# A change to a kernel

A Trainium2 kernel in raw Bass. Each change is traced through the code before it is run; then its result is given, and at the end why.

## The inputs

From the reference program:

~~~python
D_MODEL = 2048
BATCH = 1
SEQ = 256
DEPTH = 1
HEAD_DIM = 64
N_Q_HEADS = 16
N_KV_HEADS = 4
ATTN_WIDTH = N_Q_HEADS * HEAD_DIM
KV_WIDTH = N_KV_HEADS * HEAD_DIM
WINDOW = 128
BLOCK = 128
RWKV_HEAD = 64
N_RWKV_HEADS = 16
RWKV_WIDTH = N_RWKV_HEADS * RWKV_HEAD
DECAY_LORA = 64
AAA_LORA = 64
MV_LORA = 32
GATE_LORA = 160
RWKV_GN_EPS = 64e-5
ATTN_COLS = ATTN_WIDTH + 2 * KV_WIDTH
SHIFT_WIDTH = 3 * RWKV_WIDTH + DECAY_LORA + AAA_LORA + GATE_LORA
IN_WIDTH = ATTN_COLS + SHIFT_WIDTH + 2 * D_MODEL
N_GROUPS = 4
EXPERTS_PER_GROUP = 8
N_EXPERTS = N_GROUPS * EXPERTS_PER_GROUP
TOP_K = 2
EXPERT_HIDDEN = D_MODEL // 4
MOE_BLOCK = 128
NORM_EPS = 1e-5
kernel_name = "hybrid_swa_rwkv7_hmoe"
~~~

The reference program's inputs, by name, type and shape:

~~~text
x: float32 [1, 256, 2048]
attn_norm_w: float32 [1, 2048]
w_in: float32 [1, 2048, 8992]
shift_mix: float32 [1, 3360]
attn_sinks: float32 [1, 16]
rwkv_w0: float32 [1, 1024]
rwkv_w_up: float32 [1, 64, 1024]
rwkv_a0: float32 [1, 1024]
rwkv_a_up: float32 [1, 64, 1024]
rwkv_g_up: float32 [1, 160, 1024]
rwkv_k_k: float32 [1, 1024]
rwkv_k_a: float32 [1, 1024]
rwkv_r_k: float32 [1, 16, 64]
rwkv_ln_w: float32 [1, 1024]
rwkv_ln_b: float32 [1, 1024]
vres_down: float32 [0, 2048, 32]
vres_mix: float32 [0, 32]
vres_up: float32 [0, 32, 1024]
vres_v0: float32 [0, 1024]
w_branch_a: float32 [1, 1024, 2048]
w_branch_b: float32 [1, 1024, 2048]
w_out: float32 [1, 2048, 2048]
ffn_norm_w: float32 [1, 2048]
router_group_w: float32 [1, 2048, 4]
router_group_b: float32 [1, 4]
router_expert_w: float32 [1, 2048, 32]
router_expert_b: float32 [1, 32]
expert_w_gate: float32 [1, 32, 2048, 512]
expert_w_up: float32 [1, 32, 2048, 512]
expert_w_down: float32 [1, 32, 512, 2048]
final_norm_w: float32 [2048]
~~~

## The kernel

This version passes the check below. Parts that the changes do not touch are left out, as marked.

~~~python
import concourse.bass as bass
from concourse import mybir
from contextlib import ExitStack
F32 = mybir.dt.float32
F32R = mybir.dt.float32r
I32 = mybir.dt.int32
ALU = mybir.AluOpType
ACT = mybir.ActivationFunctionType
AX = mybir.AxisListType
P = 128
TOK = 256
TT = TOK // P
D = 2048
KT = D // P
HD = 64
QH, KVH = 16, 4
RW = 1024
RCT = RW // P
HALVES = 2
HJ = RCT // HALVES
LORA = 64
GLORA = 160
NEXP, NGRP, EPG = 32, 4, 8
HID = 512
GE = 4
CAP = 32
GROUPS = NEXP // GE
ATTN_W, KV_W = QH * HD, KVH * HD
Z0 = ATTN_W + 2 * KV_W
LORA0 = Z0 + 3 * RW
LORA_W = 2 * LORA + GLORA
GA0 = LORA0 + LORA_W
GB0 = GA0 + D
NORM_EPS = 1e-5
GN_EPS = 64e-5
DECAY_C = -0.6065306597126334
BIG = 1e30
SLOT = 4096
RING = 4
LAG = 3
VEC_ROWS = (("anorm", 16), ("mix", 27), ("k_k", 8), ("k_a", 8), ("r_k", 8), ("a0", 8),
            ("ln_w", 8), ("ln_b", 8))
VEC = {}
# ... lines 44 to 47 left out
NVEC = _at
CONST_COLS = (("ident", 128), ("tri", 256), ("upper", 128), ("ones", 128), ("blk", 128), ("mU", 64), ("mUi", 64),
              ("lvlT", 384), ("m1L", 64), ("eye", 64), ("dist", 256), ("iota", 32))
CC = {}
# ... lines 52 to 55 left out
NCONST = _at
# ... lines 57 to 63 left out
    def put(name, a):
        out[:, CC[name]:CC[name] + a.shape[1]] = a
# ... lines 66 to 81 left out
    def __init__(self, sem):
        self.sem, self.n, self.base = sem, 0, 0
    def on(self, ins):
        ins.then_inc(self.sem, 1)
        self.n += 1
    def last(self, eng):
        eng.wait_ge(self.sem, self.base + self.n)
    def enter(self, i, per):
        self.start, self.per = self.n, per
        self.base, self.n = self.start + i * per, 0
    def leave(self, count):
        assert self.n == self.per, (self.n, self.per)
        self.base, self.n = 0, self.start + count * self.per
def hybrid_layer(nc, a, out):
    with ExitStack() as ctx:
        def sb(name, shape, dt=F32):
            return ctx.enter_context(nc.sbuf_tensor(name, shape, dt))
        sems = {}
        def S(name):
            if name not in sems:
                sems[name] = ctx.enter_context(nc.semaphore(name))
            return sems[name]
        ring = sb("ring", [P, RING, SLOT])
# ... lines 105 to 110 left out
        sink = sb("sink", [P, QH])
        nsm = sb("nsm", [P, 8])
        rstd = sb("rstd", [P, 6])
        amax = sb("amax", [P, 8])
        aes = sb("aes", [P, 8])
        asum = sb("asum", [P, 8])
        pend = sb("pend", [P, 16])
        gn = sb("gn", [P, 3, 16])
        flag = sb("flag", [1, 1], I32)
        rbias = sb("rbias", [P, 36])
        rs = sb("rs", [P, 1280])
        ps = ctx.enter_context(nc.psum_tensor("ps", [P, 8, 512], F32))
        with ExitStack() as early:
            def over(name, shape, dt=F32R):
                return early.enter_context(nc.sbuf_tensor(name, shape, dt))
            over("below", [P, 15104], F32)
            w3 = [over(f"w_{x}", [P, 3, 1024]) for x in ("hi", "lo")]
            w1 = [over(f"w4_{x}", [P, 1, 1024]) for x in ("hi", "lo")]
            over("between", [P, 1024], F32)
            h_hi, h_lo = (over(f"h_{x}", [P, KT, TOK]) for x in ("hi", "lo"))
        arena = sb("arena", [P, 17152 + 15360])
        def C(name, n=None, at=0):
            w = dict(CONST_COLS)[name]
            return cst[:, CC[name] + at:CC[name] + at + (n or w)]
        def vec(name, i=0, n=1):
            if name == "fnorm":
                return fnorm[:, i:i + n]
            return vecT[:, VEC[name] + i:VEC[name] + i + n]
        def A(at, n):
            return arena[:, at:at + n]
        def rep(ap, n):
            return ap.unsqueeze(2).to_broadcast([ap.shape[0], ap.shape[1], n])
        def tile16(ap):
            return ap.unsqueeze(1).to_broadcast([P, 16, 64])
        HT, ZB, LZ0, LW0, AT0, T0 = 0, 4096, 10240, 11008, 15104, 17152
# ... lines 146 to 149 left out
        attnT = A(AT0, 2048).rearrange("p (c t) -> p c t", c=8)
        yT = zT[:, 16:24, :]
        def U(i, n=1):
            return A(T0 + 1024 * i, 1024 * n)
        x_sb = U(4, 4).rearrange("p (a d) -> p a d", a=TT)
        xn = U(0, 4).rearrange("p (a d) -> p a d", a=TT)
        junk = U(0, 4).rearrange("p (a d) -> p a d", a=TT)
        probs = U(0, 2).rearrange("p (h k) -> p h k", h=8)
        probsT = U(2, 2).rearrange("p (b h q) -> p b h q", b=2, h=8)
        qT = U(4, 2).rearrange("p (c t) -> p c t", c=8)
        kTa = A(T0 + 6144, 512).rearrange("p (c t) -> p c t", c=2)
        vA = A(T0 + 6656, 512).rearrange("p (a c) -> p a c", a=TT)
        mg = U(0, 4).rearrange("p (a d) -> p a d", a=TT)
        mT = U(8, 4).rearrange("p (k t) -> p k t", k=KT)
        gates = [[A(LW0 + 1024 * (2 * b + g), 1024).rearrange("p (a n) -> p a n", a=TT) for g in range(2)] for b in range(2)]
        hfn = A(HT, 4096).rearrange("p (a d) -> p a d", a=TT)
        fout = hfn
        hfT = mT
        rw = A(T0 + 12288, 576).rearrange("p (k n) -> p k n", k=KT)
        junk2 = A(ZB, 4096).rearrange("p (a d) -> p a d", a=TT)
        XS = A(4096, 2048).rearrange("p (k s) -> p k s", k=KT)
        YS = A(6144, 2048)
        SG = A(8192, 512)
        HIDB = A(8704, 512)
        HIDT = A(9216, 512).rearrange("p (k s) -> p k s", k=4)
        OH = A(9728, 256)
        OHW = A(9984, 256)
        CTB = A(10240, 256)
        FW = A(10496, 2048)
        fSG, fHID, fHT = A(4096, 1024), A(5120, 1024), A(6144, 1024)
        gtmp = rs[:, 0:1024].rearrange("p (b n) -> p b n", b=2)
        gate_d = nc.dram_tensor("gate_spill", [P, TT, 2 * D], F32, kind="Internal").ap()
        w_in = a["w_in"][0]
        block = ctx.enter_context(nc.Block())
        def cols(c0, half, w):
            return w_in[:, c0:c0 + w].rearrange("(k p) n -> p k n", p=P)[:, 8 * half:8 * half + 8, :]
        def slot(n, w=512):
            return ring[:, n % RING, 0:8 * w].rearrange("p (k n) -> p k n", k=8)
        def pieces(b):
            return [(w1[x][:, 0, :] if b == 3 else w3[x][:, b, :]) for x in range(2)]
        def hf(x, k, t0=0, n=TOK):
            return (h_hi, h_lo)[x][:, k, t0:t0 + n]
        PRODUCTS = ((0, 0), (0, 1), (1, 0))
        UZ, UQ = 48, 24
        def z_piece(x):
            c, q = x // 4, x % 4
            return NZ + c, slot(NZ + c)[:, :, 128 * q:128 * q + 128]
        def q_piece(x):
            c, q = NQ + x // 4, x % 4
            if x < 16:
                return c, slot(c).rearrange("p k (a j n) -> p k a j n", a=2, j=4)[:, :, :, q, :], \
                    lambda o: o.rearrange("p (k a n) -> p k a n", k=8, a=2)
            if q < 2:
                return c, slot(c)[:, :, 128 * q:128 * q + 128], lambda o: o.rearrange("p (k n) -> p k n", k=8)
            return c, slot(c)[:, 4 * (q - 2):4 * (q - 2) + 4, KV_W:2 * KV_W], \
                lambda o: o.rearrange("p (k n) -> p k n", k=4)
        def q_buffer(x):
            return x % 3, 4 + UZ + x - 2 if x >= 3 else 4 + UZ - 4 + x + 1
        NZ = 2
        NQ = NZ + 12
        NG = NQ + 6
        NM = NG + 16
        NO = NM + 8
        NE = NO + 8
        PER_G = 24
        @block.sync
        def _(sp):
            def load(n, dst, src, turn=0, per=0):
                if per or n >= RING:
                    sp.wait_ge(S("chunk_used"), turn * per + (n - RING + 1))
                sp.dma_start(dst, src).then_inc(S(f"slot_full{n % RING}"), 16)
            for h in range(2):
                load(h, slot(h, LORA_W), cols(LORA0, h, LORA_W))
            zc = w_in.rearrange("(k p) n -> p k n", p=P)
            for c in range(4):
                load(NZ + c, slot(NZ + c), cols(Z0 + 512 * (c // 2), c % 2, 512))
            with sp.Fori(1, 3) as i:
                for c in range(4):
# ... lines 228 to 243 left out
            with sp.Fori(0, GROUPS) as g:
                first = sp.snap(g * GE)
                for c in range(16):
                    n = NE + c
                    k = c // 2
                    sp.wait_ge(S("chunk_used"), g * PER_G + (n - RING + 1))
                    dst = ring[:, n % RING, :].rearrange("p (j n) -> p j n", j=GE)
                    src = (eu if c % 2 else eg)[:, bass.ds(first, GE), 2 * HID * k:2 * HID * (k + 1)]
                    sp.dma_start(dst, src).then_inc(S(f"slot_full{n % RING}"), 16)
                for c in range(8):
                    n = NE + 16 + c
                    kh, nh = divmod(c, 2)
                    sp.wait_ge(S("chunk_used"), g * PER_G + (n - RING + 1))
                    src = ed[:, bass.ds(first, GE), kh, 1024 * nh:1024 * nh + 1024]
                    sp.dma_start(ring[:, n % RING, :].rearrange("p (j n) -> p j n", j=GE), src)\
                        .then_inc(S(f"slot_full{n % RING}"), 16)
            sp.wait_ge(S("flag_set"), 1)
            over = sp.value_load(flag[0:1, 0:1], min_val=0, max_val=1)
            with sp.If(over > 0):
                sp.wait_ge(S("chunk_used"), NE + PER_G * GROUPS)
                with sp.Fori(0, NEXP) as e:
                    sp.wait_ge(S("fb_dn_ps"), e * 2 + 1)
                    for s in range(4):
                        w = (eg if s < 2 else eu)[:, bass.ds(e, 1), SLOT * (s % 2):SLOT * (s % 2) + SLOT]
                        sp.dma_start(ring[:, s, :], w.rearrange("p e n -> p (e n)")).then_inc(S("fb_up_in"), 16)
                    sp.wait_ge(S("fb_up_used"), e + 1)
                    for s in range(2):
# ... lines 271 to 278 left out
        @block.gpsimd
        def _(pool):
            pool.memset(vrow[:, :], 0.0).then_inc(S("vrow_zero"), 1)
            pool.wait_ge(S("const_in"), 16)
            for hh in range(HALVES):
                pool.wait_ge(S("lt_done"), hh + 1)
                for lv in range(1, 6):
                    if lv > 1:
                        pool.wait_ge(S("v1_ps"), 10 * hh + 2 * (lv - 1))
                    pool.tensor_tensor(U(6).rearrange("p (g x) -> p g x", g=16),
                                       U(8).rearrange("p (g x) -> p g x", g=16),
                                       tile16(C("lvlT", 64, 64 * lv)), ALU.mult).then_inc(S("ltm_done"), 1)
        @block.tensor
        def _(pe):
            mm = nc.tensor.matmul
            def full(n, turn=0, per=0):
                pe.wait_ge(S(f"slot_full{n % RING}"), turn * (16 * per // RING) + 16 * (n // RING + 1))
            def tp(o, i):
                return nc.tensor.transpose(o, i, C("ident")[0:i.shape[0], 0:i.shape[0]])
            def transposes(src, ev):
                for g in range(8):
                    t, kq = divmod(g, 4)
                    for q in range(4):
                        k = 4 * kq + q
                        last = tp(ps[:, g, 128 * q:128 * q + 128], src[:, t, 128 * k:128 * k + 128])
                    last.then_inc(S(ev), 1)
# ... lines 305 to 313 left out
            for t, m in enumerate((128, 128, 32)):
                for k in range(KT):
                    last = mm(ps[0:m, 4 + t, 0:TOK], slot(k // 8, LORA_W)[:, k % 8, 128 * t:128 * t + m], hT[:, k, :],
                              start=k == 0, stop=k == KT - 1)
                    if t == 2 and k % 8 == 7:
                        last.then_inc(S("chunk_used"), 1)
                if t < 2:
                    last.then_inc(S("z_ps"), 1)
            def unit(buf, out, ks, start, stop):
                hi, lo = pieces(buf)
                for n, k in enumerate(ks):
                    for p, (w, x) in enumerate(PRODUCTS):
                        last = mm(out, (hi, lo)[w][:, 128 * n:128 * n + 128], hf(x, k),
                                  start=start and n == 0 and p == 0, stop=stop and n == 7 and p == 2)
                return last
# ... lines 329 to 337 left out
            for x in range(UQ):
# ... lines 339 to 342 left out
                if x == 16:
                    pe.wait_ge(S("qkv_done"), 4)
                pe.wait_ge(S("w_lo"), UZ + x + 1)
                buf = q_buffer(x)[0]
                if b < 2 or c < 2:
# ... lines 348 to 358 left out
            def gate_half():
# ... lines 360 to 368 left out
                if t:
                    last.then_inc(S("chunk_used"), 1)
                elif h:
                    last.then_inc(S("gate_ps"), 1)
# ... lines 373 to 401 left out
            def blk(ap, hp, ci, j, w=64):
                o = w * (8 * hp + 4 * ci + j)
                return ap[:, o:o + w]
# ... lines 405 to 408 left out
            for hh in range(HALVES):
                AR = U(0, 2).rearrange("p (j w t) -> p j w t", j=HJ, w=2)
                BT = U(2).rearrange("p (j t) -> p j t", j=HJ)
                KTT = U(3).rearrange("p (j t) -> p j t", j=HJ)
                MVA = U(4, 2)
                UA = U(12, 2)
# ... lines 415 to 453 left out
                def tk(ap, c):
                    return ap[:, 64 * c:64 * c + 64]
# ... lines 456 to 531 left out
                def nU(hp, ci, j):
                    return blk(UA, hp, ci, j, 128)[:, 0:64]
                def nA(hp, ci, j):
                    return blk(UA, hp, ci, j, 128)[:, 64:128]
# ... lines 536 to 557 left out
                def state(c, hp, j):
                    s = U(14)[:, 0:256] if c == 1 else U(6)[:, 256 * (c - 2):256 * (c - 2) + 256]
                    return s[64 * hp:64 * hp + 64, 64 * j:64 * j + 64]
# ... lines 561 to 585 left out
                for j in range(HJ):
                    o = ps[:, 4 + j // 2, 256 * (j % 2):256 * (j % 2) + 256]
                    mm(o, g1w[:, hc + 128 * j:hc + 128 * j + 128], lz[:, 1, :], start=True, stop=False)
                    last = mm(o, g2w[0:32, hc + 128 * j:hc + 128 * j + 128], lz[0:32, 2, :], start=False, stop=True)
                last.then_inc(S("gt_ps"), 1)
                pe.wait_ge(S("yn_done"), hh + 1)
                for j in range(HJ):
                    for ci in range(2):
                        last = tp(ps[:, j // 2, 256 * (j % 2) + 128 * ci:256 * (j % 2) + 128 * ci + 128],
                                  U(4)[:, 512 * ci + 128 * j:512 * ci + 128 * j + 128])
                last.then_inc(S("ynt_ps"), 1)
            assert gate_part[0] == 32
            pe.wait_ge(S("y_done"), HALVES)
            with pe.Fori(0, 2) as i:
                for b in range(2):
                    for g in range(2):
                        n = NM + 2 * b + g
                        full(n, i, 4)
                        pe.wait_ge(S(("m1_done", "m2_done")[g]), i * 2 + (b + 1))
                        for t in range(TT):
                            for k in range(8):
                                last = mm(ps[:, 2 * g + t, :], (attnT, yT)[g][:, k, 128 * t:128 * t + 128],
                                          slot(n)[:, k, :], start=k == 0, stop=k == 7)
                        last.then_inc(S("chunk_used"), 1)
            pe.wait_ge(S("mg_done"), 4)
            transposes(mg, "mtr_ps")
            pe.wait_ge(S("mtr_done"), 8)
            for c in range(8):
                nb, h = divmod(c, 2)
                full(NO + c)
                for t in range(TT):
                    for k in range(8):
                        last = mm(ps[:, 2 * nb + t, :], mT[:, 8 * h + k, 128 * t:128 * t + 128], slot(NO + c)[:, k, :],
                                  start=h == 0 and k == 0, stop=h == 1 and k == 7)
                last.then_inc(S("chunk_used"), 1)
            pe.wait_ge(S("hfn_done"), 2)
            transposes(hfn, "ft_ps")
            pe.wait_ge(S("hft_done"), 8)
            pe.wait_ge(S("rw_in"), 32)
            for t in range(TT):
                for k in range(KT):
                    last = mm(ps[:, t, 0:36], hfT[:, k, 128 * t:128 * t + 128], rw[:, k, :], start=k == 0, stop=k == KT - 1)
            last.then_inc(S("lg_ps"), 1)
            pe.wait_ge(S("picks"), 1)
            AM = rs[:, 0:64].rearrange("p (a e) -> p a e", a=TT)
            mm(ps[:, 2, 0:32], C("upper"), AM[:, 0, :], start=True, stop=True)
            mm(ps[:, 3, 0:32], C("upper"), AM[:, 1, :], start=True, stop=False)
# ... lines 633 to 636 left out
            def gather(q, b_free):
                pe.wait_ge(S(f"b{q % 2}_free"), b_free)
                for k in range(4):
                    for t in range(TT):
                        last = mm(ps[:, 6 + q % 2, 128 * k:128 * k + 128],
                                  hfn[:, t, 512 * q + 128 * k:512 * q + 128 * k + 128], OH[:, 128 * t:128 * t + 128],
                                  start=t == 0, stop=t == 1)
                last.then_inc(S(f"b{q % 2}_full"), 1)
# ... lines 645 to 647 left out
            with pe.Fori(0, GROUPS) as g:
# ... lines 649 to 651 left out
                for c in range(16):
# ... lines 653 to 655 left out
                    for kk in range(2):
                        k = 2 * (c // 2) + kk
                        for j in range(GE):
                            last = mm(ps[32 * j:32 * j + 32, c % 2, :], XS[:, k, 32 * j:32 * j + 32], w[:, j, kk, :],
                                      start=k == 0, stop=k == KT - 1, tile_position=(0, 32 * j))
                    last.then_inc(S("chunk_used"), 1)
                    if c == 3:
                        for t in range(TT):
# ... lines 664 to 671 left out
                for c in range(8):
# ... lines 673 to 676 left out
                    for nb in range(2):
                        for j in range(GE):
                            last = mm(ps[32 * j:32 * j + 32, 2 + 2 * nh + nb, :], HIDT[:, kh, 32 * j:32 * j + 32],
                                      w[:, j, 512 * nb:512 * nb + 512], start=kh == 0, stop=kh == 3,
                                      tile_position=(0, 32 * j))
                    last.then_inc(S("chunk_used"), 1)
                    if c == 1:
                        pe.wait_ge(S("oh_done"), g + 2)
# ... lines 685 to 722 left out
        def _(act):
# ... lines 724 to 729 left out
            act.wait_ge(S("vrow_zero"), 1)
            def rows(name, src, at=0, n=None):
                r = VEC[name] + at
                act.dma_start(vrow[r:r + n, 0:src.shape[-1]], src).then_inc(S("vec_in"), 16)
            rows("anorm", a["attn_norm_w"][0].rearrange("(k p) -> k p", p=P), n=16)
            act.dma_start(fnorm[:, :], a["ffn_norm_w"][0].rearrange("(p k) -> p k", p=P)).then_inc(S("vec_in"), 16)
# ... lines 736 to 752 left out
            def squares(src, dst, ev):
                for t in range(TT):
                    f(dst[:, t, :], src[:, t, :], ACT.Square, accum_out=rstd[:, t:t + 1]).then_inc(S(ev), 1)
# ... lines 756 to 766 left out
            with act.Fori(0, 3) as i:
                def z_out(e):
                    c = 4 * (e // 8) + e % 4
                    act.wait_ge(S("w_used"), i * 16 + (4 + e + 1))
                    f(zT[:, bass.ds(i * 8 + c, 1), :].rearrange("p a t -> p (a t)"), ps[:, c, 0:TOK], ACT.Copy,
                      scale=omm[:, bass.ds(i * 8 + 3 + c, 1)]).then_inc(S("za_done"), 1)
                for x in range(16):
                    n, src = z_piece(x)
                    if x % 4 == 0:
                        act.wait_ge(S(f"slot_full{n % RING}"), i * 16 + 16 * (n // RING + 1))
                    act.wait_ge(S("w_used"), i * 16 + (x + 1))
                    f(pieces(x % 4)[0].rearrange("p (k n) -> p k n", k=8), src, ACT.Copy).then_inc(S("w_hi"), 1)
                    if (x - LAG) % 8 >= 4 and x >= LAG:
                        z_out(x - LAG)
# ... lines 781 to 786 left out
            def qkv_out(e):
                c = 4 * (e // 8) + e % 4
                act.wait_ge(S("w_used"), 4 + UZ + (e if c < 10 else UQ - 1) + 1)
                if c < 8:
                    f(qT[:, c, :], ps[:, c, 0:TOK], ACT.Copy, scale=HD ** -0.5).then_inc(S("qkv_done"), 1)
                elif c < 10:
                    f(kTa[:, c - 8, :], ps[:, c - 8, 0:TOK], ACT.Copy).then_inc(S("qkv_done"), 1)
                else:
                    f(vA[:, c - 10, :], ps[:, c - 8, 0:KV_W], ACT.Copy).then_inc(S("qkv_done"), 1)
            for x in range(UQ + LAG):
                if x < UQ:
                    n, src, shape = q_piece(x)
                    if x % 4 == 0:
                        act.wait_ge(S(f"slot_full{n % RING}"), 16 * (n // RING + 1))
                    buf, used = q_buffer(x)
                    act.wait_ge(S("w_used"), used)
                    f(shape(pieces(buf)[0]), src, ACT.Copy).then_inc(S("w_hi"), 1)
                if x >= LAG and (x - LAG) % 8 >= 4:
                    qkv_out(x - LAG)
            gate_tile = [0]
            def gate_out():
                q = gate_tile[0]
                gate_tile[0] += 1
                b, t = divmod(q, 2)
                act.wait_ge(*((S("chunk_used"), NG + 2 * b + 2) if t else (S("gate_ps"), b + 1)))
                if q >= 2:
                    act.wait_ge(S(f"gate_stored{t}"), 16 * b)
                f(gtmp[:, t, :], ps[:, 7, :], ACT.Sigmoid).then_inc(S("gate_out"), 1)
                act.wait_ge(S("gate_out"), q + 1)
                act.dma_start(gate_d[:, t, 512 * b:512 * b + 512], gtmp[:, t, :]).then_inc(S(f"gate_stored{t}"), 16)
            for u in range(4):
                n, hg = divmod(u, 2)
# ... lines 819 to 823 left out
                for kb in range(n + 1):
                    f(probsT[:, kb, :, :], ps[:, 4 - 2 * kb:6 - 2 * kb, :].rearrange("p b (h q) -> p (b h) q", h=4),
                      ACT.Copy).then_inc(S("pt_done"), 1)
                act.wait_ge(S("pv_ps"), u + 1)
                f(attnT[:, 4 * hg:4 * hg + 4, 128 * n:128 * n + 128], ps[:, 0, :].rearrange("p (c q) -> p c q", c=4),
                  ACT.Copy).then_inc(S("pv_done"), 1)
                gate_out()
            for hh in range(HALVES):
# ... lines 832 to 850 left out
                def byhead(dst, banks, ev):
                    f(dst, ps[:, banks:banks + 2, :].rearrange("p b (j h x) -> p (b j) h x", j=4, h=2), ACT.Copy)\
                        .then_inc(S(ev), 1)
                def blocks(ap, w):
                    return ap.rearrange("p (h g x) -> p g h x", h=2, g=8, x=w)
# ... lines 856 to 866 left out
                f(U(4, 2).rearrange("p (g x) -> p g x", g=16)[:, :, 0:64],
                  ps[:, 2:4, :].rearrange("p b (g x) -> p (b g) x", g=8), ACT.Copy).then_inc(S("mv_done"), 1)
                for lv in range(1, 6):
                    for hp in range(2):
                        act.wait_ge(S("v1_ps"), 10 * hh + 2 * (lv - 1) + hp + 1)
                        if lv > 1:
                            act.wait_ge(S("wt_ps"), 10 * hh + 2 * (lv - 2) + hp + 1)
                        f(U(14)[:, 512 * hp:512 * hp + 512], ps[:, hp, :], ACT.Copy).then_inc(S("v1_done"), 1)
                    if lv == 4:
                        gate_out()
# ... lines 877 to 879 left out
                act.wait_ge(S("y0_ps"), hh + 1)
                f(U(8).rearrange("p (b n) -> p b n", b=2), ps[:, 0:2, :], ACT.Copy).then_inc(S("y0_done"), 1)
                gate_out()
                act.wait_ge(S("yc_done"), hh + 1)
                f(U(4), U(5), ACT.Square).then_inc(S("ysq_done"), 1)
                act.wait_ge(S("var_done"), hh + 1)
                f(gn[:, 1, :], gn[:, 1, :], ACT.Sqrt).then_inc(S("gsd_done"), 1)
                gate_out()
            act.wait_ge(S("y_done"), HALVES)
            act.dma_start(x_sb[:, :, :], xv).then_inc(S("x2_in"), 16)
            act.dma_start(rw[:, :, 0:4], a["router_group_w"][0].rearrange("(p k) n -> p k n", p=P)).then_inc(S("rw_in"), 16)
            act.dma_start(rw[:, :, 4:36], a["router_expert_w"][0].rearrange("(p k) n -> p k n", p=P)).then_inc(S("rw_in"), 16)
            assert gate_tile[0] == 16
            act.wait_ge(S("gate_stored0"), 16 * 8)
            act.wait_ge(S("gate_stored1"), 16 * 8)
            for nb in range(4):
                if nb >= 2:
                    act.wait_ge(S("mg_done"), nb - 1)
                for g in range(2):
                    act.dma_start(gates[nb % 2][g], gate_d[:, :, D * g + 512 * nb:D * g + 512 * nb + 512])\
                        .then_inc(S(f"gate_in{nb % 2}"), 16)
            act.wait_ge(S("mg_done"), 4)
            act.dma_start(FW, a["final_norm_w"].partition_broadcast(P)).then_inc(S("fw_in"), 16)
            act.wait_ge(S("x2_done"), 4)
            squares(x_sb, junk2, "ss_done")
            act.wait_ge(S("ms_done"), 2)
            f(rstd[:, 2:4], rstd[:, 2:4], ACT.Sqrt).then_inc(S("rt_done"), 1)
            act.wait_ge(S("rt_in"), 1)
            f(rs[:, 400:408], rs[:, 400:408], ACT.Exp).then_inc(S("rt_ex"), 1)
            act.wait_ge(S("rt_in"), 2)
            f(rs[:, 408:410], rs[:, 408:410], ACT.Exp).then_inc(S("rt_ex"), 1)
            act.sem_inc(S("ys_done"), 1)
            with act.Fori(0, GROUPS) as g:
                act.wait_ge(S("b0_full"), g * 7 + 3)
                f(CTB, ps[:, 6, 0:256], ACT.Copy).then_inc(S("b0_free"), 1)
                act.wait_ge(S("chunk_used"), g * PER_G + (NE + 16))
                f(SG, ps[:, 0, :], ACT.Sigmoid).then_inc(S("sgh_done"), 1)
                act.wait_ge(S("b1_full"), g * 7 + 3)
                f(HIDT.rearrange("p k s -> p (k s)"), ps[:, 7, :], ACT.Copy).then_inc(S("b1_free"), 1)
                act.wait_ge(S("chunk_used"), g * PER_G + (NE + PER_G))
                f(YS.rearrange("p (b n) -> p b n", b=4), ps[:, 2:6, :], ACT.Copy).then_inc(S("ys_done"), 1)
            act.wait_ge(S("b0_free"), 7 * GROUPS + 3)
            act.wait_ge(S("b1_free"), 7 * GROUPS + 3)
            over = act.value_load(flag[0:1, 0:1], min_val=0, max_val=1)
            with act.If(over > 0):
                with act.Fori(0, NEXP) as e:
                    act.wait_ge(S("fb_up_used"), e + 1)
                    f(fSG.rearrange("p (b n) -> p b n", b=2), ps[:, 0:2, :], ACT.Sigmoid).then_inc(S("fb_sg"), 1)
                    act.wait_ge(S("fb_ht_ps"), e + 1)
                    f(fHT.rearrange("p (b n) -> p b n", b=2), ps[:, 4:6, :], ACT.Copy).then_inc(S("fb_ht"), 1)
                act.wait_ge(S("fb_acc"), TT * NEXP + 1)
                act.nop()
# ... lines 932 to 935 left out
        def _(dve):
            v = nc.vector
            st = Steps(S("dve_step"))
            def step(ins):
                st.on(ins)
                st.last(dve)
            def inv_rms(r):
                dve.wait_ge(S("ss_done"), 2 * r + 2)
                v.tensor_scalar(rstd[:, 2:4], rstd[:, 0:2], 1.0 / D, NORM_EPS, ALU.mult, ALU.add).then_inc(S("ms_done"), 1)
                dve.wait_ge(S("rt_done"), r + 1)
                step(v.reciprocal(rstd[:, 4:6], rstd[:, 2:4]))
            def evac(dst, scale, ps_ev, ev):
                for g in range(8):
                    t, kq = divmod(g, 4)
                    dve.wait_ge(S(ps_ev), g + 1)
                    o = dst[:, 4 * kq:4 * kq + 4, 128 * t:128 * t + 128]
                    i = ps[:, g, :].rearrange("p (k t) -> p k t", k=4)
                    if scale:
                        v.tensor_tensor(o, i, rep(vec(scale, 4 * kq, 4), 128), ALU.mult).then_inc(S(ev), 1)
                    else:
                        v.tensor_copy(o, i).then_inc(S(ev), 1)
            inv_rms(0)
            for t in range(TT):
                v.tensor_scalar(xn[:, t, :], x_sb[:, t, :], rstd[:, 4 + t:5 + t], None, ALU.mult).then_inc(S("xn_done"), 1)
            dve.wait_ge(S("vt_ps"), 1)
            step(v.tensor_copy(vecT[:, 0:NVEC], ps[:, 0, 0:NVEC]))
# ... lines 962 to 966 left out
            dve.wait_ge(S("h_hi_done"), 1)
            v.tensor_tensor(h_lo[:, :, :], hT, h_hi[:, :, :].bitcast(F32), ALU.subtract).then_inc(S("h_lo_done"), 1)
            for t, m in enumerate((128, 128, 32)):
                dve.wait_ge(S("za_done"), t + 1)
                v.scalar_tensor_tensor(out=lz[0:m, t, 1:TOK], in0=ps[0:m, 4 + t, 0:TOK - 1], scalar=vec("mix", t)[0:m],
                                       in1=lz[0:m, t, 1:TOK], op0=ALU.mult, op1=ALU.add).then_inc(S("z_done"), 1)
            with dve.Fori(0, 3) as i:
                def z_mix(e):
                    c = 4 * (e // 8) + e % 4
                    dve.wait_ge(S("za_done"), i * 8 + 4 + c)
                    z = zT[:, bass.ds(i * 8 + c, 1), 1:TOK].rearrange("p a t -> p (a t)")
                    v.scalar_tensor_tensor(out=z, in0=ps[:, c, 0:TOK - 1],
                                           scalar=vecT[:, bass.ds(i * 8 + (VEC["mix"] + 3 + c), 1)],
                                           in1=z, op0=ALU.mult, op1=ALU.add).then_inc(S("z_done"), 1)
                for x in range(16):
                    n, src = z_piece(x)
                    hi, lo = (o.rearrange("p (k n) -> p k n", k=8) for o in pieces(x % 4))
                    dve.wait_ge(S("w_hi"), i * 16 + (x + 1))
                    v.tensor_tensor(lo, src, hi.bitcast(F32), ALU.subtract).then_inc(S("w_lo"), 1)
                    if x % 4 == 3:
                        dve.wait_ge(S("w_lo"), i * 16 + (x + 1))
                        dve.sem_inc(S("chunk_used"), 1)
# ... lines 989 to 992 left out
            for x in range(UQ):
                n, src, shape = q_piece(x)
                hi, lo = (shape(o) for o in pieces(q_buffer(x)[0]))
                dve.wait_ge(S("w_hi"), UZ + x + 1)
                v.tensor_tensor(lo, src, hi.bitcast(F32), ALU.subtract).then_inc(S("w_lo"), 1)
                if x % 4 == 3:
                    dve.wait_ge(S("w_lo"), UZ + x + 1)
                    dve.sem_inc(S("chunk_used"), 1)
            dve.wait_ge(S("z_done"), 27)
# ... lines 1002 to 1025 left out
            for hh in range(HALVES):
                def ch(ap):
                    return ap.rearrange("p (j t) -> p j t", j=HJ)
                def g16(ap):
                    return ap.rearrange("p (g x) -> p g x", g=16)
                c0 = HJ * hh
                zr, zk, zv = (zT[:, 8 * w + c0:8 * w + c0 + HJ, :] for w in range(3))
                AR = U(0, 2).rearrange("p (j w t) -> p j w t", j=HJ, w=2)
                if hh:
                    dve.wait_ge(S("y_done"), hh)
                v.tensor_tensor(ch(U(6)), zk, rep(vec("k_k", c0, HJ), TOK), ALU.mult).then_inc(S("kkr_done"), 1)
                dve.wait_ge(S("a_done"), hh + 1)
                for j in range(HJ):
# ... lines 1039 to 1043 left out
                step(v.tensor_tensor(ch(U(12)), zr, zk, ALU.mult))
                v.tensor_tensor(ch(U(12)), ch(U(12)), rep(vec("r_k", c0, HJ), TOK), ALU.mult).then_inc(S("rk_done"), 1)
                dve.wait_ge(S("nrm_done"), hh + 1)
                step(v.tensor_scalar(U(11), U(11), 1e-12, None, ALU.max))
# ... lines 1048 to 1115 left out
                Y = U(8)
# ... lines 1117 to 1120 left out
                step(v.tensor_scalar(gn[:, 0, :], gn[:, 0, :], 1.0 / HD, None, ALU.mult))
                v.tensor_tensor(g16(U(5)), g16(Y), rep(gn[:, 0, :], 64), ALU.subtract).then_inc(S("yc_done"), 1)
                dve.wait_ge(S("ysq_done"), hh + 1)
                step(v.tensor_reduce(gn[:, 1, :], g16(U(4)), AX.X, ALU.add))
# ... lines 1125 to 1130 left out
                                           rep(gn[:, 2, 8 * hp:8 * hp + 8], 64), ALU.mult)
                last.then_inc(S("yn_done"), 1)
                dve.wait_ge(S("ynt_ps"), hh + 1)
                for j in range(HJ):
                    last = v.tensor_scalar(ch(U(5))[:, j, :], ps[:, j // 2, 256 * (j % 2):256 * (j % 2) + 256],
                                           vec("ln_w", c0 + j), vec("ln_b", c0 + j), ALU.mult, ALU.add)
                step(last)
                dve.wait_ge(S("bon_done"), hh + 1)
                step(v.tensor_tensor(ch(U(5)), ch(U(5)), zr, ALU.add))
                dve.wait_ge(S("gt_ps"), hh + 1)
                v.tensor_tensor(zv, ch(U(5)), ps[:, 4:6, :].rearrange("p b (j t) -> p (b j) t", j=2), ALU.mult)\
                    .then_inc(S("y_done"), 1)
            dve.sem_inc(S("m1_done"), 1)
            dve.sem_inc(S("m2_done"), 1)
            with dve.Fori(0, 2) as i:
                for b in range(2):
                    ga, gb = gates[b]
                    dve.wait_ge(S(f"gate_in{b}"), i * 32 + 32)
                    for g in range(2):
                        dve.wait_ge(S("chunk_used"), i * 4 + (NM + 2 * b + g + 1))
                        v.tensor_tensor(gates[b][g], gates[b][g], ps[:, 2 * g:2 * g + 2, :], ALU.mult)\
                            .then_inc(S(("m1_done", "m2_done")[g]), 1)
                    dve.wait_ge(S("m1_done"), i * 2 + (b + 2))
                    dve.wait_ge(S("m2_done"), i * 2 + (b + 2))
                    v.tensor_tensor(mg[:, :, bass.ds(i * 1024 + 512 * b, 512)], ga, gb, ALU.add)\
                        .then_inc(S("mg_done"), 1)
            evac(mT, None, "mtr_ps", "mtr_done")
            dve.wait_ge(S("x2_in"), 16)
            for nb in range(4):
                dve.wait_ge(S("chunk_used"), NO + 2 * nb + 2)
                xs = x_sb[:, :, 512 * nb:512 * nb + 512]
                v.tensor_tensor(xs, xs, ps[:, 2 * nb:2 * nb + 2, :], ALU.add).then_inc(S("x2_done"), 1)
            dve.wait_ge(S("x2_done"), 4)
            inv_rms(1)
            for t in range(TT):
                v.tensor_scalar(hfn[:, t, :].rearrange("q (k p) -> q k p", k=KT),
                                x_sb[:, t, :].rearrange("q (p k) -> q k p", k=KT), rstd[:, 4 + t:5 + t], None, ALU.mult).then_inc(S("hfn_done"), 1)
            evac(hfT, "fnorm", "ft_ps", "hft_done")
            def R(at, n, w=None):
                r = rs[:, at:at + TT * n]
                return r.rearrange("p (a n) -> p a n", a=TT)
            AM, WT, POS, WOV = R(0, 32), R(64, 32), R(128, 32), R(192, 32)
            LG, EL, EQ, OH1 = R(256, 36), R(416, 32), R(480, 32), R(544, 32)
            GX, EX = R(400, 4), rs[:, 408:410]
            GM, GI, GOH, GS = rs[:, 608:610], rs[:, 610:612], R(612, 4), rs[:, 620:622]
            M1, M2, MI, W1, W2 = (rs[:, 622 + 2 * i:624 + 2 * i] for i in range(5))
            CNT = rs[:, 640:641]
            TMP = R(648, 32)
# ... lines 1179 to 1181 left out
            def both(ap, n):
                return ap.unsqueeze(1).to_broadcast([P, TT, n])
            step(v.tensor_tensor(LG, ps[:, 0:2, 0:36], both(rbias[:, :], 36), ALU.add))
            gl = LG[:, :, 0:4]
            step(v.tensor_reduce(GM, gl, AX.X, ALU.max))
            v.tensor_tensor(GX, gl, rep(GM, 4), ALU.subtract).then_inc(S("rt_in"), 1)
            step(v.tensor_tensor(GOH, gl, rep(GM, 4), ALU.is_equal))
            step(v.scalar_tensor_tensor(out=GOH, in0=GOH, scalar=-64.0, in1=both(iota[:, 0:4], 4), op0=ALU.mult, op1=ALU.add))
# ... lines 1190 to 1195 left out
            def first_best(m, oh):
                step(v.tensor_reduce(m, EL, AX.X, ALU.max))
                step(v.tensor_tensor(oh, EL, rep(m, 32), ALU.is_equal))
                step(v.scalar_tensor_tensor(out=oh, in0=oh, scalar=-64.0, in1=both(iota, 32), op0=ALU.mult, op1=ALU.add))
                step(v.tensor_reduce(MI, oh, AX.X, ALU.min))
                step(v.tensor_tensor(oh, oh, rep(MI, 32), ALU.is_equal))
            first_best(M1, OH1)
            step(v.scalar_tensor_tensor(out=EL, in0=OH1, scalar=-3 * BIG, in1=EL, op0=ALU.mult, op1=ALU.add))
            first_best(M2, EQ)
            v.tensor_tensor(EX, M2, M1, ALU.subtract).then_inc(S("rt_in"), 1)
            v.tensor_tensor(AM, OH1, EQ, ALU.add).then_inc(S("picks"), 1)
            dve.wait_ge(S("rt_ex"), 2)
# ... lines 1208 to 1222 left out
            step(v.tensor_reduce(CNT, ps[:, 4, 0:32], AX.X, ALU.max))
            v.tensor_scalar(flag[0:1, 0:1], CNT[0:1], CAP + 0.5, None, ALU.is_ge).then_inc(S("flag_set"), 1)
            for ev in ("b0_free", "b1_free", "hid_done"):
                dve.sem_inc(S(ev), 1)
            def one_hots(where):
                for t in range(TT):
                    o = OH[:, 128 * t:128 * t + 128].rearrange("p (j s) -> p j s", j=GE)
                    last = v.tensor_tensor(o, iota.unsqueeze(1).to_broadcast([P, GE, CAP]),
                                           rep(rs[:, where(128 + 32 * t)], CAP), ALU.is_equal)
                step(last)
                for t in range(TT):
                    o = OH[:, 128 * t:128 * t + 128].rearrange("p (j s) -> p j s", j=GE)
                    ow = OHW[:, 128 * t:128 * t + 128].rearrange("p (j s) -> p j s", j=GE)
                    last = v.tensor_tensor(ow, o, rep(rs[:, where(64 + 32 * t)], CAP), ALU.mult)
                last.then_inc(S("oh_done"), 1)
            def gathered(q):
                v.tensor_tensor(XS[:, 4 * q:4 * q + 4, :], ps[:, 6 + q % 2, :].rearrange("p (k s) -> p k s", k=4),
                                rep(vec("fnorm", 4 * q, 4), 128), ALU.mult).then_inc(S(f"b{q % 2}_free"), 1)
# ... lines 1241 to 1287 left out
_INS = ["x", "attn_norm_w", "w_in", "shift_mix", "attn_sinks", "rwkv_w0", "rwkv_w_up", "rwkv_a0", "rwkv_a_up",
# ... lines 1289 to 1291 left out
def kernel(**inputs):
# ... lines 1293 to 1301 left out
    for key, arr in arrays.items():
        aps[key[3:]] = nc.dram_tensor(key, arr.shape, _mybir.dt.from_np(arr.dtype), kind="ExternalInput").ap()
    out = nc.dram_tensor("out", (1, TOK, D), F32, kind="ExternalOutput").ap()
# ... lines 1305 to 1308 left out
~~~

## The check

Each version is built for the chip and then run in the instruction-level simulator with its race detector on. The run must end, and the outputs must be finite and agree with the reference within bounds. A version can fail by a data race, a semaphore race, a deadlock, NaN or inf, wrong values, a read of memory that it has not written, or a refusal by the build. The simulator fills memory that was never written with NaN and refuses most reads of bytes that still belong to an earlier tile.

## Change 1, to the kernel above

~~~diff
--- before.py
+++ after.py
@@ -120,14 +120,20 @@
         rbias = sb("rbias", [P, 36])
         rs = sb("rs", [P, 1280])
         ps = ctx.enter_context(nc.psum_tensor("ps", [P, 8, 512], F32))
+        def over(stack, name, shape, dt=F32R):
+            return stack.enter_context(nc.sbuf_tensor(name, shape, dt))
         with ExitStack() as early:
-            def over(name, shape, dt=F32R):
-                return early.enter_context(nc.sbuf_tensor(name, shape, dt))
-            over("below", [P, 15104], F32)
-            w3 = [over(f"w_{x}", [P, 3, 1024]) for x in ("hi", "lo")]
-            w1 = [over(f"w4_{x}", [P, 1, 1024]) for x in ("hi", "lo")]
-            over("between", [P, 1024], F32)
-            h_hi, h_lo = (over(f"h_{x}", [P, KT, TOK]) for x in ("hi", "lo"))
+            over(early, "below_w", [P, 15104], F32)
+            w3 = [over(early, f"w_{x}", [P, 3, 1024]) for x in ("hi", "lo")]
+            w1 = [over(early, f"w4_{x}", [P, 1, 1024]) for x in ("hi", "lo")]
+            over(early, "below_h", [P, 1024], F32)
+            h_hi, h_lo = (over(early, f"h_{x}", [P, KT, TOK]) for x in ("hi", "lo"))
+        with ExitStack() as late:
+            m_hi, m_lo = (over(late, f"m_{x}", [P, KT, TOK]) for x in ("hi", "lo"))
+            over(late, "below_v4", [P, 15104 - 8192], F32)
+            v1_ = [over(late, f"v4_{x}", [P, 1, 1024]) for x in ("hi", "lo")]
+            over(late, "below_v", [P, 8192], F32)
+            v3 = [over(late, f"v_{x}", [P, 3, 1024]) for x in ("hi", "lo")]
         arena = sb("arena", [P, 17152 + 15360])
         def C(name, n=None, at=0):
             w = dict(CONST_COLS)[name]
@@ -189,8 +195,10 @@
             return [(w1[x][:, 0, :] if b == 3 else w3[x][:, b, :]) for x in range(2)]
         def hf(x, k, t0=0, n=TOK):
             return (h_hi, h_lo)[x][:, k, t0:t0 + n]
+        def late_pieces(b):
+            return [(v1_[x][:, 0, :] if b == 3 else v3[x][:, b, :]) for x in range(2)]
         PRODUCTS = ((0, 0), (0, 1), (1, 0))
-        UZ, UQ = 48, 24
+        UZ, UQ, UM, UO = 48, 24, 32, 32
         def z_piece(x):
             c, q = x // 4, x % 4
             return NZ + c, slot(NZ + c)[:, :, 128 * q:128 * q + 128]
@@ -203,6 +211,8 @@
                 return c, slot(c)[:, :, 128 * q:128 * q + 128], lambda o: o.rearrange("p (k n) -> p k n", k=8)
             return c, slot(c)[:, 4 * (q - 2):4 * (q - 2) + 4, KV_W:2 * KV_W], \
                 lambda o: o.rearrange("p (k n) -> p k n", k=4)
+        def v_piece(x):
+            return x // 4, ring[:, x // 4 % RING, 1024 * (x % 4):1024 * (x % 4) + 1024]
         def q_buffer(x):
             return x % 3, 4 + UZ + x - 2 if x >= 3 else 4 + UZ - 4 + x + 1
         NZ = 2
@@ -212,6 +222,7 @@
         NO = NM + 8
         NE = NO + 8
         PER_G = 24
+        assert NM % RING == 0 and NO % RING == 0
         @block.sync
         def _(sp):
             def load(n, dst, src, turn=0, per=0):
@@ -288,6 +299,15 @@
                     pool.tensor_tensor(U(6).rearrange("p (g x) -> p g x", g=16),
                                        U(8).rearrange("p (g x) -> p g x", g=16),
                                        tile16(C("lvlT", 64, 64 * lv)), ALU.mult).then_inc(S("ltm_done"), 1)
+            pool.wait_ge(S("y_done"), HALVES)
+            for t in range(TT):
+                pool.wait_ge(S(f"gate_stored{t}"), 16 * 8)
+            for nb in range(4):
+                if nb >= 2:
+                    pool.wait_ge(S("mg_done"), nb - 1)
+                for g in range(2):
+                    pool.dma_start(gates[nb % 2][g], gate_d[:, :, D * g + 512 * nb:D * g + 512 * nb + 512])\
+                        .then_inc(S(f"gate_in{nb % 2}"), 16)
         @block.tensor
         def _(pe):
             mm = nc.tensor.matmul
@@ -595,29 +615,31 @@
                                   U(4)[:, 512 * ci + 128 * j:512 * ci + 128 * j + 128])
                 last.then_inc(S("ynt_ps"), 1)
             assert gate_part[0] == 32
-            pe.wait_ge(S("y_done"), HALVES)
+            def late_unit(buf, bank, ks, start, stop):
+                for t in range(TT):
+                    for n, k in enumerate(ks):
+                        for p, (w, x) in enumerate(PRODUCTS):
+                            last = mm(ps[:, bank + t, :], (m_hi, m_lo)[x][:, k, 128 * t:128 * t + 128],
+                                      late_pieces(buf)[w][:, 512 * n:512 * n + 512],
+                                      start=start and n == 0 and p == 0, stop=stop and n == 1 and p == 2)
+                last.then_inc(S("v_used"), 1)
+            pe.wait_ge(S("m_lo_done"), 2)
             with pe.Fori(0, 2) as i:
-                for b in range(2):
-                    for g in range(2):
-                        n = NM + 2 * b + g
-                        full(n, i, 4)
+                for x in range(16):
+                    c, q = divmod(x, 4)
+                    b, g = divmod(c, 2)
+                    if q == 0:
                         pe.wait_ge(S(("m1_done", "m2_done")[g]), i * 2 + (b + 1))
-                        for t in range(TT):
-                            for k in range(8):
-                                last = mm(ps[:, 2 * g + t, :], (attnT, yT)[g][:, k, 128 * t:128 * t + 128],
-                                          slot(n)[:, k, :], start=k == 0, stop=k == 7)
-                        last.then_inc(S("chunk_used"), 1)
+                    pe.wait_ge(S("v_lo"), i * 16 + (x + 1))
+                    late_unit(x % 4, 2 * g, range(8 * g + 2 * q, 8 * g + 2 * q + 2), q == 0, q == 3)
             pe.wait_ge(S("mg_done"), 4)
             transposes(mg, "mtr_ps")
-            pe.wait_ge(S("mtr_done"), 8)
-            for c in range(8):
+            pe.wait_ge(S("m_lo_done"), 2 + 8)
+            for x in range(UO):
+                c, q = divmod(x, 4)
                 nb, h = divmod(c, 2)
-                full(NO + c)
-                for t in range(TT):
-                    for k in range(8):
-                        last = mm(ps[:, 2 * nb + t, :], mT[:, 8 * h + k, 128 * t:128 * t + 128], slot(NO + c)[:, k, :],
-                                  start=h == 0 and k == 0, stop=h == 1 and k == 7)
-                last.then_inc(S("chunk_used"), 1)
+                pe.wait_ge(S("v_lo"), UM + x + 1)
+                late_unit(x % 4, 2 * nb, range(8 * h + 2 * q, 8 * h + 2 * q + 2), h == 0 and q == 0, h == 1 and q == 3)
             pe.wait_ge(S("hfn_done"), 2)
             transposes(hfn, "ft_ps")
             pe.wait_ge(S("hft_done"), 8)
@@ -890,14 +912,27 @@
             act.dma_start(rw[:, :, 0:4], a["router_group_w"][0].rearrange("(p k) n -> p k n", p=P)).then_inc(S("rw_in"), 16)
             act.dma_start(rw[:, :, 4:36], a["router_expert_w"][0].rearrange("(p k) n -> p k n", p=P)).then_inc(S("rw_in"), 16)
             assert gate_tile[0] == 16
-            act.wait_ge(S("gate_stored0"), 16 * 8)
-            act.wait_ge(S("gate_stored1"), 16 * 8)
-            for nb in range(4):
-                if nb >= 2:
-                    act.wait_ge(S("mg_done"), nb - 1)
-                for g in range(2):
-                    act.dma_start(gates[nb % 2][g], gate_d[:, :, D * g + 512 * nb:D * g + 512 * nb + 512])\
-                        .then_inc(S(f"gate_in{nb % 2}"), 16)
+            f(m_hi[:, 0:8, :], attnT, ACT.Copy).then_inc(S("m_hi_done"), 1)
+            f(m_hi[:, 8:16, :], yT, ACT.Copy).then_inc(S("m_hi_done"), 1)
+            with act.Fori(0, 2) as i:
+                for x in range(16):
+                    c, src = v_piece(x)
+                    if x % 4 == 0:
+                        act.wait_ge(S(f"slot_full{c}"), i * 16 + 16 * (NM // RING + 1))
+                    act.wait_ge(S("v_used"), i * 16 + (x + 1))
+                    f(late_pieces(x % 4)[0], src, ACT.Copy).then_inc(S("v_hi"), 1)
+            for x in range(UO):
+                c, src = v_piece(x)
+                if x % 4 == 0:
+                    act.wait_ge(S(f"slot_full{c % RING}"), 16 * ((NO + c) // RING + 1))
+                act.wait_ge(S("v_used"), UM + x + 1)
+                f(late_pieces(x % 4)[0], src, ACT.Copy).then_inc(S("v_hi"), 1)
+                if x == 3:
+                    for g in range(8):
+                        t, kq = divmod(g, 4)
+                        act.wait_ge(S("mtr_ps"), g + 1)
+                        f(m_hi[:, 4 * kq:4 * kq + 4, 128 * t:128 * t + 128],
+                          ps[:, g, :].rearrange("p (k t) -> p k t", k=4), ACT.Copy).then_inc(S("m_hi_done"), 1)
             act.wait_ge(S("mg_done"), 4)
             act.dma_start(FW, a["final_norm_w"].partition_broadcast(P)).then_inc(S("fw_in"), 16)
             act.wait_ge(S("x2_done"), 4)
@@ -1140,26 +1175,57 @@
                 dve.wait_ge(S("gt_ps"), hh + 1)
                 v.tensor_tensor(zv, ch(U(5)), ps[:, 4:6, :].rearrange("p b (j t) -> p (b j) t", j=2), ALU.mult)\
                     .then_inc(S("y_done"), 1)
+            for h, src in enumerate((attnT, yT)):
+                o = slice(8 * h, 8 * h + 8)
+                dve.wait_ge(S("m_hi_done"), h + 1)
+                v.tensor_tensor(m_lo[:, o, :], src, m_hi[:, o, :].bitcast(F32), ALU.subtract)\
+                    .then_inc(S("m_lo_done"), 1)
+            dve.wait_ge(S("m_lo_done"), 2)
+            dve.sem_inc(S("v_used"), 4)
             dve.sem_inc(S("m1_done"), 1)
             dve.sem_inc(S("m2_done"), 1)
+            def v_lo(x, hi_count, lo_count):
+                hi, lo = late_pieces(x % 4)
+                dve.wait_ge(S("v_hi"), hi_count)
+                v.tensor_tensor(lo, v_piece(x)[1], hi.bitcast(F32), ALU.subtract).then_inc(S("v_lo"), 1)
+                if x % 4 == 3:
+                    dve.wait_ge(S("v_lo"), lo_count)
+                    dve.sem_inc(S("chunk_used"), 1)
             with dve.Fori(0, 2) as i:
-                for b in range(2):
-                    ga, gb = gates[b]
-                    dve.wait_ge(S(f"gate_in{b}"), i * 32 + 32)
-                    for g in range(2):
-                        dve.wait_ge(S("chunk_used"), i * 4 + (NM + 2 * b + g + 1))
-                        v.tensor_tensor(gates[b][g], gates[b][g], ps[:, 2 * g:2 * g + 2, :], ALU.mult)\
-                            .then_inc(S(("m1_done", "m2_done")[g]), 1)
-                    dve.wait_ge(S("m1_done"), i * 2 + (b + 2))
-                    dve.wait_ge(S("m2_done"), i * 2 + (b + 2))
-                    v.tensor_tensor(mg[:, :, bass.ds(i * 1024 + 512 * b, 512)], ga, gb, ALU.add)\
-                        .then_inc(S("mg_done"), 1)
-            evac(mT, None, "mtr_ps", "mtr_done")
-            dve.wait_ge(S("x2_in"), 16)
-            for nb in range(4):
-                dve.wait_ge(S("chunk_used"), NO + 2 * nb + 2)
+                def gated(c):
+                    b, g = divmod(c, 2)
+                    if g == 0:
+                        dve.wait_ge(S(f"gate_in{b}"), i * 32 + 32)
+                    dve.wait_ge(S("v_used"), i * 16 + (4 + 4 * c + 4))
+                    v.tensor_tensor(gates[b][g], gates[b][g], ps[:, 2 * g:2 * g + 2, :], ALU.mult)\
+                        .then_inc(S(("m1_done", "m2_done")[g]), 1)
+                    if g:
+                        dve.wait_ge(S("m1_done"), i * 2 + (b + 2))
+                        dve.wait_ge(S("m2_done"), i * 2 + (b + 2))
+                        v.tensor_tensor(mg[:, :, bass.ds(i * 1024 + 512 * b, 512)], gates[b][0], gates[b][1], ALU.add)\
+                            .then_inc(S("mg_done"), 1)
+                for x in range(16):
+                    v_lo(x, i * 16 + (x + 1), i * 16 + (x + 1))
+                    if x >= 4 + LAG - 1 and (x - LAG) % 4 == 3:
+                        gated((x - LAG) // 4)
+                gated(3)
+            def x2(nb):
+                dve.wait_ge(S("v_used"), 4 + UM + 8 * nb + 8)
                 xs = x_sb[:, :, 512 * nb:512 * nb + 512]
                 v.tensor_tensor(xs, xs, ps[:, 2 * nb:2 * nb + 2, :], ALU.add).then_inc(S("x2_done"), 1)
+            dve.wait_ge(S("x2_in"), 16)
+            for x in range(UO):
+                v_lo(x, UM + x + 1, UM + x + 1)
+                if x == 3:
+                    for g in range(8):
+                        t, kq = divmod(g, 4)
+                        o = (slice(0, P), slice(4 * kq, 4 * kq + 4), slice(128 * t, 128 * t + 128))
+                        dve.wait_ge(S("m_hi_done"), 2 + g + 1)
+                        v.tensor_tensor(m_lo[o], ps[:, g, :].rearrange("p (k t) -> p k t", k=4), m_hi[o].bitcast(F32),
+                                        ALU.subtract).then_inc(S("m_lo_done"), 1)
+                if x > 8 and (x - LAG) % 8 == 7:
+                    x2((x - LAG) // 8)
+            x2(3)
             dve.wait_ge(S("x2_done"), 4)
             inv_rms(1)
             for t in range(TT):
~~~

### Trace

1. The diff in order.
- Allocation: `over` takes a stack. The early names change, and a `late` stack adds `m_hi`, `m_lo`, `v1_`, `v3` (F32R) under the arena.
- `late_pieces`, `v_piece`, `UM`, `UO` and an assert on NM and NO.
- gpsimd: gate reloads move here, with waits on `y_done`, `gate_stored0/1`, `mg_done`, increments of `gate_in0/1`.
- tensor: `late_unit` writes banks `bank + t`, waits `v_lo`, `m_lo_done`, increments `v_used`. Its `full(...)` waits go.
- scalar: copies into `m_hi` and the hi pieces, with `m_hi_done`, `v_hi`, `v_used`, `slot_full`, `mtr_ps`.
- vector: writes `m_lo` and the lo pieces, then `gated` and `x2`. `chunk_used` now comes from here.

2. Addresses, in fp32 columns from the arena base. Early check: 15104 + 6144 + 2048 + 1024 = 24320, and `h_hi`, `h_lo` end at 32512, the arena's length. Late: `m_hi` 0..4096, `m_lo` 4096..8192, pad to 15104, `v1_` hi 15104..16128, lo 16128..17152, pad to 25344, `v3` hi 25344..28416, lo 28416..31488. This ends below 32512, so SBUF does not grow.

3. Is anything live under `m_hi` and `m_lo`? `m_hi` covers HT. The gate tiles' evacuations precede this on the scalar engine, and they wait for the products that read hT. `m_lo` covers zT columns 4096..8192, chunks 0 to 15; yT is chunks 16 to 23, at 8192..10240. The new copies follow `y_done` at HALVES, so zr and zk have had their last printed reads. No overlap with a live tensor appears here.

4. Does `v1_` destroy attnT, which is at 15104..17152? Unit 3 writes it after `act.wait_ge(S("v_used"), i * 16 + (x + 1))`. The first credit is `dve.sem_inc(S("v_used"), 4)`, behind `dve.wait_ge(S("m_lo_done"), 2)`. Both readers of attnT, the hi copy and the subtraction, have completed by then. Closed by that wait.

5. Ring and counts. NQ = 14, NG = 20, NM = 36, NO = 44, so the assert holds. `slot_full{c}` at i = 0 waits 160, at i = 1 176; the output projection starts at 192. Each piece is 1024 columns, i.e. two k rows of 512, matching `range(8 * g + 2 * q, ...)` and `512 * n`. `chunk_used` rises four times per trip, 8 in all, then 8 more, as before. It is signalled after `v_lo` completes, and `v_lo` follows the hi copy of the same piece, so both ring readers are done.

6. Can the three engines deadlock? Trip 0: unit 0 needs credit 1 of 4. At x = 4 scalar needs `v_used` 5, unit 0's completion. Vector reaches `gated(0)` at x = 6 after needing `v_used` 7, i.e. unit 2, then waits 8, unit 3. Unit 4 needs `m2_done` 1, already given. Unit 8 needs `m1_done` 2, from `gated(0)`. `gated(1)` is at x = 10, `gated(2)` at 14, `gated(3)` after the units. Unit 12 needs `m2_done` 2, from `gated(1)`. Unit 16 needs `m1_done` 3, from `gated(2)`. The last gated wait is 16 + 20 = 36. No cycle.

7. Output projection: scalar at x = 3 needs `v_used` 36, reached when the 32 merge units end, then waits for the transposes. Tensor needs `mg_done` 4, issued by vector before it enters this loop. Tensor then waits `m_lo_done` 10, so all eight banks have been read before banks 0 and 1 are rewritten. `x2` fires at x = 10, 18, 26 and after the loop, with waits 44, 52, 60, 68; the final total is 4 + 64 = 68. Each bank's accumulation starts at h = 0, q = 0, n = 0, p = 0, for each t in its own bank. Correct.

8. Gate reloads on gpsimd target LW0, SBUF only. The stored tiles are covered by `gate_stored` 128 each, and reuse by `mg_done` 1 and 2. Both loads of a pair must reach 32 per trip, and the next pair on that semaphore is issued only after `mg_done` shows the previous 32 were consumed. The Trainium skill's DMA page warns that transfers sharing a semaphore fill each other's count; here only the full pair total is awaited.

9. What else lives under `v3`, 25344..31488? x_sb is U(4,4), 21248..25344, and ends just below. mg is 17152..21248. mT/hfT at 25344..29440 is now written only by the later router evacuation, after the units end. That leaves `rw = A(T0 + 12288, 576)`: 17152 + 12288 = 29440, up to 30016. Lo piece 1 is 28416 + 1024 = 29440..30464. It covers all of rw.

10. Is rw loaded after the last lo piece 1 write? No: `act.dma_start(rw[:, :, 0:4], ...)` and the 4:36 load remain right after `act.wait_ge(S("y_done"), HALVES)`, ahead of the `m_hi` copies. Their completion is `rw_in`, awaited only by `pe.wait_ge(S("rw_in"), 32)` before the router product, among printed lines. Vector's `v_lo(1, ...)` waits only `v_hi` at 2, then subtracts into 29440..30464. Its chain goes back to scalar's issue of the DMA, not its completion. The DMA page says issue does not mean landed; only the full completion count does. Thus a DMA write and a vector write touch the same bytes with nothing ordering them.

11. Does another version of the order rescue it? In the former kernel the large late matrices left 29440 onward free, so the early load was safe. Now even if the DMA lands first, units 1, 5, 9 and so on rewrite the region, through unit 29 of the output projection. On a chip the router product then reads low weight parts as router weights: finite but wrong logits and picks. So on a chip wrong values would follow behind the race.

12. Weighing. The overlap of rw with lo piece 1 is exact, present on every schedule, and the missing `rw_in` wait makes it a race at the first trip. The overwritten router weights matter only later, at the router. Other new accesses close at their waits. The forecast is a data race between the rw load and the vector engine's second lo piece, reported before any values are compared.

Verdict before the run: it fails with a data race (chance of passing: 3 in 100).

### Result

The version failed with a data race.

~~~text
RaceCondition: Single-core race (core 0)
WRITE(v_lo) without proper synchronization with prior op WRITE(arena) that updates rw_in to 16, but this WRITE only waited on rw_in >= 0. The prior op is SDMA packets on HWDGE queue of Activation (qActDynamicHW) engines 0,1,2,3,4,5,6,7,8,9,10,11,12,13,14,15 (#39 on engine 0).
Prior Instruction I-5844 : ACT DMACopy out=[dt.float32@arena_set+29440:[[32512, 128], [36, 16], [1, 4]]] in=[dt.float32@in_router_group_w_set:[[4, 2048], [1, 1], [1, 4]]] queue=qActDynamicHW mode=Copy oob_is_err=True cce_op=AluOpType.bypass single_packet=False ant_dge_precooked=False  update:S[rw_in]+=16
Current Instruction I-6842 : DVE TensorTensor wait:S[v_hi]>=R[DVE_tmp_6839] out=[dt.float32r@v_lo_set+1024:[[3072, 128], [1, 1024]]] in=[dt.float32@ring_set+1024:[[16384, 128], [1, 1024]], dt.float32@v_hi_set+1024:[[3072, 128], [1, 1024]]] op=AluOpType.subtract  update:S[v_lo]++1
~~~

## Trying a fix

Steps 9 and 10 found this fault: `WRITE(arena)` at +29440, rows 36 wide with 4 taken, is the `rw[:, :, 0:4]` load with `rw_in`; `v_lo_set+1024` is lo piece 1, whose subtraction waited for `v_hi` but for no count of `rw_in`. By step 11 the load must follow the last unit, so waiting before the first is too little.

~~~diff
--- before.py
+++ after.py
@@ -910,6 +910,4 @@
             act.wait_ge(S("y_done"), HALVES)
             act.dma_start(x_sb[:, :, :], xv).then_inc(S("x2_in"), 16)
-            act.dma_start(rw[:, :, 0:4], a["router_group_w"][0].rearrange("(p k) n -> p k n", p=P)).then_inc(S("rw_in"), 16)
-            act.dma_start(rw[:, :, 4:36], a["router_expert_w"][0].rearrange("(p k) n -> p k n", p=P)).then_inc(S("rw_in"), 16)
             assert gate_tile[0] == 16
             f(m_hi[:, 0:8, :], attnT, ACT.Copy).then_inc(S("m_hi_done"), 1)
@@ -937,4 +935,6 @@
             act.dma_start(FW, a["final_norm_w"].partition_broadcast(P)).then_inc(S("fw_in"), 16)
             act.wait_ge(S("x2_done"), 4)
+            act.dma_start(rw[:, :, 0:4], a["router_group_w"][0].rearrange("(p k) n -> p k n", p=P)).then_inc(S("rw_in"), 16)
+            act.dma_start(rw[:, :, 4:36], a["router_expert_w"][0].rearrange("(p k) n -> p k n", p=P)).then_inc(S("rw_in"), 16)
             squares(x_sb, junk2, "ss_done")
             act.wait_ge(S("ms_done"), 2)
~~~

The fourth `x2_done` follows `v_used` at 68, so every subtraction and every late unit has finished before either `rw` load is issued. `hfT` ends at 29440, where `rw` begins. `rw_in` still totals 32 and tensor still waits for it; no engine waits for `rw_in` ahead of work that scalar needs before the loads, so no cycle arises. The remaining risk is a second fault hidden behind this early one, such as reuse of ground touched by left-out lines. Chance of passing: 85 in 100.

The patched version passed the check.

The run confirms that nothing else in the change fails the check; the patched version was not run on a chip. That no engine waits for `rw_in` ahead of work that scalar needs before the loads rests on left-out lines as well; the pass shows no deadlock there. The patch cures the fault: both loads follow every write of lo piece 1. It gives up overlapping them with the merge and output projection. "the load must follow the last unit" is too strong: at this address unit 29 is the last whose split uses lo piece 1; units 30 and 31 leave `rw` alone.

## Why change 1 failed

The rule comes from the message, and the Trainium skill's DMA page agrees: data has landed only at the full completion count, so issuing the load orders nothing for a later write to the same bytes. In the former kernel no split weight pieces existed there during the late products, and `mT` ended at 29440, so the early load was safe.

A chip would be harmed too. Even if the load had landed before the first subtraction, the lo pieces of units 1, 5 and so on to 29 of the output projection would overwrite `rw` before the router reads it (not run).

The trace in hindsight. The forecast was right, by the real cause: steps 9 and 10 found the overlap and the missing wait. The layout sums, the `slot_full` values 160, 176 and 192, and the `v_used` waits up to 68 recount correctly. Step 3 places zT's chunks although its definition is left out. Step 11's second effect, router weights overwritten even after a landed load, follows from the code but was not run; the patched version lacks it, since the loads now come after the last write of a piece. Its pass in the simulator bears out steps 4 to 8 there only.

To carry over. When a change lays new buffers under an arena by padding, list every arena view live during their use, small preloaded ones like `rw` included, and compare its column range with each new piece. For any shared range, check one of two orders: the piece is written only after the load's full completion count and the last read of the loaded data, or the load is issued only after the last write and the last read of the piece, as in the patch.
